# A change to a kernel

A Trainium2 kernel in Tile. Each change is traced through the code before it is run; then its result is given, and at the end why.

## The inputs

From the reference program:

~~~python
D_MODEL = 1024
BATCH = 1
SEQ = 256
DEPTH = 2
A_HEADS = 4
A_DK = 128
A_DV = 256
A_QK = A_HEADS * A_DK
A_V = A_HEADS * A_DV
GATE_SOFT_CAP = 15.0
B_HEADS = 8
B_DK = 128
B_DV = 128
B_WIDTH = B_HEADS * B_DK
CONV_K = 4
CHUNK = 64
D_FF = ((8 * D_MODEL // 3 + 255) // 256) * 256
DEEPNORM_ALPHA = (2.0 * DEPTH) ** 0.25
DEEPNORM_BETA = (8.0 * DEPTH) ** -0.25
LN_EPS = 1e-5
RMS_EPS = 1e-6
IN_SIZES = (A_QK, A_QK, A_V, A_V, A_HEADS, A_HEADS, 3 * B_WIDTH, B_WIDTH, B_HEADS, B_HEADS, D_MODEL, D_MODEL)
N_IN = sum(IN_SIZES)
SPLIT_POINTS = tuple(int(v) for v in np.cumsum(IN_SIZES)[:-1])
HEAD_DIM = 64
D_RNN = D_MODEL // 2
H_RNN = D_RNN // HEAD_DIM
RNN_BLOCK = D_RNN // H_RNN
CONV_W = 4
RG_C = 8.0
H_FOX = (D_MODEL // 2) // HEAD_DIM
FOX_W = H_FOX * HEAD_DIM
H_SB = D_MODEL // HEAD_DIM
SB_W = H_SB * HEAD_DIM
D_FF_2 = 11 * D_MODEL // 4
Q_BLOCK = 128
N_EVEN = (DEPTH + 1) // 2
N_ODD = DEPTH // 2
HY_IN = 2 * D_RNN + 3 * FOX_W + H_FOX
HY_MIX = D_RNN + FOX_W
def setup_inputs(seed=0):
    out = dict(first_inputs(seed))
    for name, value in second_inputs(seed + 1).items():
        if name != "x":
            out[name + "_2"] = value
    return out
def setup_inputs(seed=0):
    import zlib
    import numpy as np
    out = dict(_drawn_inputs(seed))
    spreads = {}
    factors = {'b_igate': 8.0,
     'g_mlstm_norm': 49.804,
     'g_gdn_norm': 8.0,
     'rg_conv_b_2': 3.22,
     'rg_gate_b_2': 23.084,
     'fox_qk_norm_2': 4.15}
    for name, (base, spread) in spreads.items():
        noise = np.random.default_rng([zlib.crc32(name.encode()), seed]).standard_normal(out[name].shape)
        drawn = base * np.exp(spread * noise) if base else spread * noise
        out[name] = jnp.asarray(drawn.astype(out[name].dtype))
    for name, factor in factors.items():
        out[name] = (out[name] * factor).astype(out[name].dtype)
    return out
~~~

## The kernel

This version passes the check below. Parts that the changes do not touch are left out, as marked.

~~~python
import math
from contextlib import ExitStack
import concourse.bass as bass
from concourse import mybir
from concourse.masks import make_identity
F32 = mybir.dt.float32
F32R = mybir.dt.float32r
BF16 = mybir.dt.bfloat16
AF = mybir.ActivationFunctionType
ALU = mybir.AluOpType
AX = mybir.AxisListType
PSUM = bass.MemoryType.PSUM
DRAM = bass.MemoryType.DRAM
P = 128
T = 256
D = 1024
KD = D // P
DFF = 2816
FFN_BLOCKS = [(512 * j, 512) for j in range(5)] + [(2560, 256)]
DEPTH = 2
ALPHA = (2.0 * DEPTH) ** 0.25
LN_EPS = 1e-5
RMS_EPS = 1e-6
NEG = -30000.0
def bc(ap, axis, n):
    a = ap.unsqueeze(axis)
    shape = list(a.shape)
    shape[axis] = n
    return a.to_broadcast(shape)
class Task:
    def __init__(self, gen):
        self.gen, self.due, self.after, self.done = gen, 0.0, (), False
class XT:
    def __init__(self, hl):
        self.hl, self.ready = hl, [None, None]
class Net:
    RAW_BUFS = 4
    W_BUFS = 8
    FFN_EXTRA = 6
    LATE = 1
    SB_EXTRA = 6
    SB_V = (1, 2)
    def __init__(self, tc, a, es):
# ... lines 44 to 48 left out
        self.cp = es.enter_context(tc.tile_pool(name="const", bufs=1))
        self.wp = es.enter_context(tc.tile_pool(name="weights", bufs=1))
        self.xp = es.enter_context(tc.tile_pool(name="xs", bufs=1))
        self.pp = es.enter_context(tc.tile_pool(name="psum", bufs=1, space=PSUM))
        self.dp = es.enter_context(tc.tile_pool(name="bounce", bufs=2, space=DRAM))
        self.x = []
        for m in range(2):
            t = self.cp.tile([P, D], F32, name=f"x{m}")
            nc.sync.dma_start(out=t, in_=a["x"][0, m * P:(m + 1) * P])
            self.x.append(t)
        self.consts()
    def spawn(self, gen):
        t = Task(gen)
        self.step(t)
        if not t.done:
            self.tasks.append(t)
        return t
    def step(self, t):
        was, self.pumping = self.pumping, True
        try:
            d = next(t.gen)
            t.after, d = d if isinstance(d, tuple) else ((), d)
            t.due = self.clock + d
        except StopIteration:
            t.done = True
        self.pumping = was
    def runnable(self, t):
        if t.after:
            if not all(o is None or o.done for o in t.after):
                return False
            t.after = ()
            t.due = max(t.due, self.clock)
        return t.due <= self.clock
    def pump(self):
        if self.pumping:
            return
        again = True
        while again:
            again = False
            for t in list(self.tasks):
                if self.runnable(t):
                    self.step(t)
                    again = True
            self.tasks = [t for t in self.tasks if not t.done]
    def wait(self, *ts):
        ts = [t for t in ts if t is not None]
        while not all(t.done for t in ts):
            self.pump()
            if all(t.done for t in ts):
                break
            self.clock = min(t.due for t in self.tasks if not t.after)
    def mm(self, out, lhsT, rhs, start=True, stop=True):
        n = 1
        for d in rhs.shape[1:]:
            n *= d
        self.clock += n * (4 if rhs.dtype == F32 else 1) / 2400.0
        self.nc.tensor.matmul(out, lhsT, rhs, start=start, stop=stop)
    def tp(self, out, src, ident=None):
        self.clock += src.shape[0] * 2 / 2400.0
        self.nc.tensor.transpose(out, src, self.ident if ident is None else ident)
    def pool(self, name, side=None):
        return self.tc.tile_pool(name=name, bufs=1, side=side, reuse_waits="tile")
    def banks(self, **n):
        self.nbanks = dict(n, pg=3)
        self.ph = self.tc.tile_pool(name="banks", bufs=1, space=PSUM, reuse_waits="tile")
        return self.ph
    def nm(self, s):
        self.n += 1
        return f"{s}_{self.n}"
    def tile(self, pool, shape, tag, bufs=1, dt=F32, pad=None):
        return pool.tile(shape, dt, tag=tag, bufs=bufs, name=self.nm(tag), padded_shape=pad)
    def ps(self, shape, tag="acc"):
        pool = self.pp if tag == "pg" else self.bp
        return self.tile(pool, shape, tag, self.nbanks[tag], pad=[P, 512] if len(shape) == 2 else None)
    def consts(self):
        nc, cp = self.nc, self.cp
        self.ident = cp.tile([P, P], F32, name="ident")
        make_identity(nc, self.ident)
        self.identr = cp.tile([P, P], F32R, name="identr")
        nc.vector.tensor_copy(self.identr, self.ident)
        self.triu = cp.tile([P, T], F32, name="triu")
        nc.vector.memset(self.triu, 1.0)
        nc.gpsimd.affine_select(self.triu, self.triu, [[1, T]], ALU.is_ge, 0.0, 0, -1)
        self.triur = cp.tile([P, T], F32R, name="triur")
# ... lines 133 to 135 left out
        with self.pool("masks") as mp:
            for name, step, cm, base in masks:
                tmp = mp.tile([P, P], F32, name=name + "_t")
                r = cp.tile([P, P], F32R, name=name)
# ... lines 140 to 143 left out
        blk = cp.tile([P, P // 16], F32, name="blk")
# ... lines 145 to 147 left out
        self.even, self.odd, self.nodd = (cp.tile([P, 1], F32, name=w) for w in ("even", "odd", "nodd"))
# ... lines 149 to 151 left out
        self.mhalf = cp.tile([P, 1], F32, name="mhalf")
        nc.vector.memset(self.mhalf, -0.5)
        self.zero = cp.tile([P, 1], F32, name="zero")
        nc.vector.memset(self.zero, 0.0)
    def wload(self, src, extra=None):
        nc = self.nc
        out = []
        kt, n = src.shape[0] // P, src.shape[1]
        src = src.rearrange("(k p) n -> p k n", p=P)
        kc = 1024 // n
        for k in range(0, kt, kc):
            w = min(kc, kt - k)
            raw = self.tile(self.wp, [P, w, n], "raw", self.RAW_BUFS, pad=[P, kc, n])
            nc.sync.dma_start(out=raw, in_=src[:, k:k + w])
            pool, bufs = extra[:2] if extra and k // kc >= extra[2] else (self.wp, self.W_BUFS)
            hi = self.tile(pool, [P, w, n], "hi", bufs, F32R, pad=[P, kc, n])
            lo = self.tile(pool, [P, w, n], "lo", bufs, F32R, pad=[P, kc, n])
            nc.scalar.copy(hi, raw)
            nc.vector.tensor_tensor(lo, raw, hi.bitcast(F32), op=ALU.subtract)
            out += [(hi[:, j], lo[:, j]) for j in range(w)]
        return out
    def ahead(self, n=None):
        n = len(self.later) if n is None else n
        self.early += [self.wload(s) for s in self.later[:n]]
        self.later = self.later[n:]
    def wfirst(self, src):
        return self.early.pop(0) if self.early else self.wload(src)
    def wsmall(self, srcs, tiles):
        nc = self.nc
        raw, hi, lo = tiles
        c = 0
        for s in srcs:
            nc.gpsimd.dma_start(out=raw[:, :, c:c + s.shape[1]], in_=s.rearrange("(k p) n -> p k n", p=P))
            c += s.shape[1]
        nc.vector.tensor_copy(hi, raw)
        nc.vector.tensor_tensor(lo, raw, hi.bitcast(F32), op=ALU.subtract)
        return [(hi[:, k], lo[:, k]) for k in range(KD)]
    def mm3(self, ps, a, b, start, stop):
        self.mm(ps, a[1], b[0], start=start, stop=False)
        self.mm(ps, a[0], b[0], start=False, stop=False)
        self.mm(ps, a[0], b[1], start=False, stop=stop)
        self.pump()
    def tok(self, xT, wk, m):
        self.wait(xT.ready[m])
        n = wk[0][0].shape[1]
        ps = self.ps([P, n], "pg")
        for k, w in enumerate(wk):
            xs = [t[:, k, m * P:(m + 1) * P] for t in xT.hl]
            self.mm3(ps, xs, w, k == 0, k == len(wk) - 1)
        return ps
    def feat(self, xT, wk, j):
        self.wait(*xT.ready)
        ps = self.ps([P, T], "pg")
        for k, w in enumerate(wk):
            ws = [t[:, j * P:(j + 1) * P] for t in w]
            self.mm3(ps, ws, [t[:, k] for t in xT.hl], k == 0, k == len(wk) - 1)
        return ps
    def feat2(self, xT, wk, j):
        self.wait(*xT.ready)
        ps = self.ps([P, 2, T], "pg")
        for i in range(2):
            for k, w in enumerate(wk):
                ws = [t[:, (j + i) * P:(j + i + 1) * P] for t in w]
                self.mm3(ps[:, i], ws, [t[:, k] for t in xT.hl], k == 0, k == len(wk) - 1)
        return ps
    def to_T(self, src, nblk, m, xT, kb, scale=None, delay=0.0, tag="tr"):
        yield delay
        for q in range(0, nblk, 4):
            nb = min(4, nblk - q)
            ps = self.ps([P, 4, P], tag)
            for j in range(nb):
                self.tp(ps[:, j], src[:, (q + j) * P:(q + j + 1) * P])
            self.split(ps[:, :nb], [t[:, kb + q:kb + q + nb, m * P:(m + 1) * P] for t in xT.hl], scale)
            yield 1.0
    def split(self, ps, out, scale=None):
        nc = self.nc
        hi, lo = out
        if scale is None:
            nc.scalar.copy(hi, ps)
            nc.vector.tensor_tensor(lo, ps, hi.bitcast(F32), op=ALU.subtract)
        else:
            nc.scalar.mul(hi, ps, scale)
            nc.vector.scalar_tensor_tensor(lo, ps, scale, hi.bitcast(F32), op0=ALU.mult, op1=ALU.subtract)
    def new_T(self, pool=None, tag="xT"):
        return XT([self.tile(pool or self.xp, [P, KD, T], tag + s, dt=F32R) for s in ("h", "l")])
    def rsqrt(self, out, v, scale=None, eps=None):
        nc = self.nc
        if scale is not None:
            nc.vector.tensor_scalar(out, v, scale, eps, op0=ALU.mult, op1=ALU.add)
        else:
            nc.vector.tensor_scalar(out, v, eps, None, op0=ALU.add)
        shape = list(out.shape)
        mh = self.mhalf[:shape[0], 0:1]
        if len(shape) == 3:
            mh = mh.unsqueeze(2)
        nc.gpsimd.tensor_tensor(out, out, mh.to_broadcast(shape), op=ALU.pow)
    def bcast_row(self, pool, src, tag, n):
        t = self.tile(pool, [P, n], tag)
        self.nc.gpsimd.dma_start(out=t, in_=src.partition_broadcast(P))
        return t
    def layernorm(self, m, g, b, fp):
        nc = self.nc
        x = self.x[m]
        st = self.tile(fp, [P, 2, 6], "lnst", 2)
        for n in range(2):
            nc.vector.bn_stats(out=st[:, n], in_=x[:, n * 512:(n + 1) * 512])
        mv = self.tile(fp, [P, 2], "lnmv", 2)
        nc.vector.bn_aggr(out=mv, in_=st)
        rs = self.tile(fp, [P, 1], "lnrs", 2)
# ... lines 261 to 265 left out
    def next_input(self, rms, fp):
        nc = self.nc
        xT = self.new_T()
        g = None if rms is None else self.bcast_row(fp, rms, "rmsg", D)
        def fill(m, delay):
            if g is None:
                xT.ready[m] = self.spawn(self.to_T(self.x[m], KD, m, xT, 0, delay=delay, tag="pg"))
                return
            xn = self.tile(self.wp, [P, D], "raw", self.RAW_BUFS)
            ms = self.tile(fp, [P, 1], "ms", 2)
            nc.scalar.activation(xn, self.x[m], AF.Square, accum_out=ms)
            self.rsqrt(ms, ms, 1.0 / D, RMS_EPS)
            for n in range(2):
                c = slice(n * 512, (n + 1) * 512)
                nc.vector.scalar_tensor_tensor(xn[:, c], self.x[m][:, c], ms, g[:, c], op0=ALU.mult, op1=ALU.mult)
            xT.ready[m] = self.spawn(self.to_T(xn, KD, m, xT, 0, delay=delay + 4.0, tag="pg"))
        return xT, fill
    def x_T(self):
        xT = self.new_T()
        for m in range(2):
            xT.ready[m] = self.spawn(self.to_T(self.x[m], KD, m, xT, 0, tag="pg"))
        return xT
    def ffn(self, xT, w_up, w_down, finish, fp):
# ... lines 289 to 292 left out
        def down(j, m, st):
            hT, dw = st
            self.wait(hT.ready[m])
            kt = FFN_BLOCKS[j][1] // P
            for k in range(kt):
                hs = [t[:, k, m * P:(m + 1) * P] for t in hT.hl]
                for n in range(2):
                    self.mm3(acc[m][n], hs, dw[n][k], j == 0 and k == 0, j == nb - 1 and k == kt - 1)
        sts = []
        for j, (c0, w) in enumerate(FFN_BLOCKS):
            gw, uw = [self.wfirst(w_up[:, c:c + w]) for c in (c0, DFF + c0)]
            hT = XT([self.tile(fp, [P, 4, T], "hT" + s, 2, F32R) for s in ("h", "l")])
            if j == 0:
                for m in range(2):
                    sg = self.tile(fp, [P, 512], "sg", 2)
# ... lines 308 to 310 left out
            else:
                for i in range(0, w // P, 2):
                    pg, pu = [self.feat2(xT, ws, i) for ws in (gw, uw)]
                    sg = self.tile(fp, [P, 2, T], "sg", 2)
# ... lines 315 to 333 left out
            def fin(m, acc):
                nonlocal nxt
                for n in range(2):
                    xs = self.x[m][:, n * 512:(n + 1) * 512]
                    nc.vector.scalar_tensor_tensor(xs, xs, ALPHA, acc[n], op0=ALU.mult, op1=ALU.add)
                self.layernorm(m, g, b, fp)
                nxt = nxt or self.next_input(rms, fp)
                nxt[1](m, 7.0)
            self.ffn(xT, a["w_ffn_up"][l], a["w_ffn_down"][l], fin, fp)
        return nxt[0]
    def first_mix(self, l, xT):
        nc, a = self.nc, self.a
        w_in = a["w_in"][l]
        with self.pool("mix") as mp, self.banks(acc=3, tr=2) as self.bp:
            num = self.tile(mp, [P, 2, D], "num")
            og = self.tile(mp, [P, 2, D], "og")
            es = ExitStack()
            pa = es.enter_context(self.pool("gdn", "right"))
            with self.pool("mlstm") as pm:
# ... lines 353 to 358 left out
                t_0 = self.spawn(self.gdn_solve(0, gt, g0, og, pa))
                self.wait(t_a)
            eb = ExitStack()
            pm = eb.enter_context(self.pool("branches"))
            haT = self.mlstm_out(l, xT, w_in, gt, num, mp, pm)
            self.wait(t_0)
            g1 = self.gdn_keys(1, xT, w_in, gt, pa)
            self.gdn_vq(1, xT, w_in, gt, g1, pa)
            t_1 = self.spawn(self.gdn_solve(1, gt, g1, og, pa))
            y = self.tile(mp, [P, KD, T], "num")
            self.branch_a(l, xT, w_in, haT, y, mp)
            hbT = self.gdn_out(l, xT, w_in, gt, og, (t_0, t_1), mp, pm)
            self.wait(t_1)
            es.close()
            with self.pool("out", "right") as pb:
# ... lines 374 to 377 left out
    def gates(self, l, xT, w_in, mp, pa, pm):
        nc, a = self.nc, self.a
        V, S = nc.vector, nc.scalar
        mm = nc.tensor.matmul
        tl = self.tile
# ... lines 383 to 401 left out
        pf = self.few(xT, wsm, pa, "k2", 3)
# ... lines 403 to 413 left out
    def few(self, xT, wk, pool, tag, bufs):
        n = wk[0][0].shape[1]
        self.wait(*xT.ready)
        ps = self.ps([n, T], "pg")
        for k, w in enumerate(wk):
            self.mm3(ps, w, [t[:, k] for t in xT.hl], k == 0, k == KD - 1)
        f = self.tile(pool, [n, T], tag, bufs, pad=[P, T])
        self.nc.vector.tensor_copy(f, ps)
        return f
    def few_rows(self, f):
        n = f.shape[0]
        pt = self.ps([P, 2, n], "tr")
        for m in range(2):
            self.tp(pt[:, m], f[:, m * P:(m + 1) * P], self.ident[:n, :n])
        return pt
    def gate_chain(self, pf, bias, sm, coef, t, mp, pm):
        nc = self.nc
        V, S, mm = nc.vector, nc.scalar, self.mm
        yield 1.0
        V.tensor_tensor(sm, self.few_rows(pf), bc(bias, 1, 2), op=ALU.add)
# ... lines 434 to 461 left out
        ar = self.tile(mp, [4, T], "ga", 6, pad=[4, 512])
# ... lines 463 to 473 left out
    def softplus(self, out, x, pool, shape):
        nc = self.nc
        t = self.tile(pool, shape, "sp_t")
        nc.vector.scalar_tensor_tensor(t, x, -1.0, x, op0=ALU.mult, op1=ALU.max)
        nc.scalar.activation(t, t, AF.Exp, scale=-1.0)
        nc.scalar.activation(t, t, AF.Ln, bias=1.0)
        nc.vector.scalar_tensor_tensor(out, x, 0.0, t, op0=ALU.max, op1=ALU.add)
    def conv2silu(self, out, ps, cw, blk, pool):
        nc = self.nc
        w = [cw[:, j * 24 + blk:j * 24 + blk + 1] for j in range(4)]
        c = self.tile(pool, [P, T], "cv", 3)
        nc.scalar.mul(c, ps, w[3])
        for s in (1, 2, 3):
            nc.vector.scalar_tensor_tensor(c[:, s:], ps[:, :T - s], w[3 - s], c[:, s:], op0=ALU.mult, op1=ALU.add)
        nc.scalar.activation(out, c, AF.Tanh, scale=0.5)
        nc.vector.scalar_tensor_tensor(out, out, 1.0, c, op0=ALU.add, op1=ALU.mult)
    def gdn_keys(self, hg, xT, w_in, gt, pa):
        tl = self.tile
        g = dict(ktok=tl(pa, [P, 2, 4, P], "ktok"), ss=tl(pa, [P, 2, 4], "ss", 2), knT=tl(pa, [P, 4, T], "knT"))
        w = self.wload(w_in[:, 4104 + 512 * hg:4104 + 512 * hg + 512])
        ts = [self.spawn(self.key_rows(g, i, self.feat(xT, w, i), gt["cw"], 8 + 4 * hg + i, pa)) for i in range(4)]
        g["keys"] = self.spawn(self.gdn_inverse(hg, gt, g, ts, pa))
        return g
    def key_rows(self, g, i, ps, cw, blk, pa):
        S = self.nc.scalar
        k2 = self.tile(pa, [P, T], "k2", 3)
        self.conv2silu(k2, ps, cw, blk, pa)
        yield 3.5
        pt = self.ps([P, 2, P], "tr")
        for m in range(2):
            self.tp(pt[:, m], k2[:, m * P:(m + 1) * P])
        S.copy(g["ktok"][:, :, i], pt)
        junk = self.tile(pa, [P, P], "junk", 1, BF16)
        for m in range(2):
            S.activation(junk, pt[:, m], AF.Square, accum_out=g["ss"][:, m, i:i + 1])
    def gdn_inverse(self, hg, gt, g, ts, pa):
        nc = self.nc
        V, S, tl, mm = nc.vector, nc.scalar, self.tile, self.mm
# ... lines 512 to 514 left out
        E = g["E"] = tl(pa, [P, 2, 4, P], "E")
        U = g["U"] = tl(pa, [P, 2, 4, P], "U")
# ... lines 517 to 551 left out
        s1 = self.dp.tile([8, 8, 16, 16], F32, name=self.nm("s1"), tag="s1")
# ... lines 553 to 571 left out
        s2 = self.dp.tile([8, 8, 2, 16, 16], F32, name=self.nm("s2"), tag="s2")
        dma(out=s2.rearrange("b s t i c -> (b s) (t i c)"), in_=db.rearrange("p t i c -> p (t i c)"))
        C = tl(pa, [P, 8, 2, 16], "C")
# ... lines 575 to 579 left out
    def gdn_vq(self, hg, xT, w_in, gt, g, pa):
        tl = self.tile
        h0 = hg * 4
        g["vt"] = tl(pa, [P, 2, 4, P], "vt")
        w = self.wload(w_in[:, 5128 + 512 * hg:5128 + 512 * hg + 512])
        ts = [self.spawn(self.value_rows(g, i, self.feat(xT, w, i), gt["cw"], 16 + h0 + i, pa)) for i in range(4)]
        g["qT"] = tl(pa, [P, 4, T], "qT")
        g["fq"] = tl(pa, [P, 2, 4], "fq", 2)
        w = self.wload(w_in[:, 3080 + 512 * hg:3080 + 512 * hg + 512])
        ts += [self.spawn(self.query_norm(g, i, self.feat(xT, w, i), gt["cw"], h0 + i, pa)) for i in range(4)]
        g["vq"] = ts
    def value_rows(self, g, i, ps, cw, blk, pa):
        v2 = self.tile(pa, [P, T], "k2", 3)
        self.conv2silu(v2, ps, cw, blk, pa)
        yield 3.5
        pt = self.ps([P, 2, P], "tr")
        for m in range(2):
            self.tp(pt[:, m], v2[:, m * P:(m + 1) * P])
        self.nc.scalar.mul(g["vt"][:, :, i], pt, 0.5)
    def query_norm(self, g, i, ps, cw, blk, pa):
        qT = g["qT"]
        self.conv2silu(qT[:, i], ps, cw, blk, pa)
        q2 = self.tile(pa, [P, T], "k2", 3)
        self.nc.scalar.activation(q2, qT[:, i], AF.Square)
        yield 4.0
        pq = self.ps([P, 2], "tr")
        for m in range(2):
            self.mm(pq[:, m:m + 1], q2[:, m * P:(m + 1) * P], self.ones[:, 0:1])
        self.nc.vector.tensor_copy(g["fq"][:, :, i], pq)
    def doubling(self, g, m, pa):
        nc = self.nc
        V, S, tl, mm = nc.vector, nc.scalar, self.tile, self.mm
# ... lines 612 to 617 left out
        Y = tl(pa, [P, 4, 32], "Yn", 2, pad=[P, 4, 64])
# ... lines 619 to 621 left out
        py = self.ps([P, 4, 16])
# ... lines 623 to 637 left out
        py = self.ps([P, 4, 32])
# ... lines 639 to 641 left out
        Y = tl(pa, [P, 4, 32], "Yn", 2, pad=[P, 4, 64])
# ... lines 643 to 662 left out
        py = self.ps([P, 4, 64])
        for i in range(4):
            mm(py[hi, i], U[lo, i, hi], c64[lo, 1, i])
        Y = tl(pa, [P, 4, 64], "Yn", 2)
# ... lines 667 to 676 left out
        V, S, tl, mm = nc.vector, nc.scalar, self.tile, self.mm
# ... lines 678 to 680 left out
        ts = [self.spawn(self.doubling(g, m, pa)) for m in range(2)]
# ... lines 682 to 739 left out
    def mlstm_v(self, xT, w_in, pm):
        nc = self.nc
        va = self.tile(pm, [P, 2, 4, T + 1], "va")
        nc.vector.memset(va[:, :, :, T:T + 1], 1.0)
        ws = [self.wfirst(w_in[:, 1024 + 512 * n:1536 + 512 * n]) for n in range(2)]
        for m in range(2):
            for n, w in enumerate(ws):
                nc.scalar.copy(va[:, m, 2 * n:2 * n + 2, :T], self.tok(xT, w, m).rearrange("p (h c) -> p h c", c=T))
        return va
    def mlstm_qk(self, xT, w_in, pm):
        qaT = self.tile(pm, [P, 4, T], "qaT")
        kaT = self.tile(pm, [P, 4, T], "kaT")
        for c0, dst, sc in ((0, qaT, P ** -0.5), (512, kaT, 1.0)):
            w = self.wload(w_in[:, c0:c0 + 512])
            for i in range(4):
                self.nc.scalar.mul(dst[:, i], self.feat(xT, w, i), sc)
        return qaT, kaT
    def mlstm(self, va, qaT, kaT, gt, num, mp, pa):
        nc = self.nc
        V, S, tl, mm = nc.vector, nc.scalar, self.tile, self.mm
# ... lines 760 to 763 left out
        for h in range(4):
# ... lines 765 to 770 left out
            W = tl(mp, [P, 384], "ga", 6, pad=[P, 512])
# ... lines 772 to 796 left out
    def gate(self, xT, wg, m, mp):
        t = self.tile(mp, [P, 512], "ga", 6)
        self.nc.scalar.activation(t, self.tok(xT, wg, m), AF.Tanh, scale=0.5)
        return t
    def mlstm_out(self, l, xT, w_in, gt, num, mp, pm):
        nc, a = self.nc, self.a
        V, tl = nc.vector, self.tile
        fh = gt["fh"]
        haT = self.new_T(pm, "haT")
        ts = []
        for n in range(2):
# ... lines 808 to 810 left out
            for m in range(2):
                t = self.gate(xT, w, m, mp)
                V.scalar_tensor_tensor(t, t, 1.0, gh, op0=ALU.add, op1=ALU.mult)
                for h in (2 * n, 2 * n + 1):
                    hs = slice(h * T, (h + 1) * T)
                    V.scalar_tensor_tensor(num[:, m, hs], num[:, m, hs], fh[:, m, h:h + 1],
                                           t[:, h * T - n * 512:(h + 1) * T - n * 512], op0=ALU.mult, op1=ALU.mult)
                ts.append(self.spawn(self.to_T(num[:, m, c], 4, m, haT, 4 * n, delay=2.6)))
        for m in range(2):
            haT.ready[m] = self.spawn(self.join(ts[m::2]))
        return haT
    def join(self, ts):
        yield tuple(ts), 0.0
    def gate2(self, xT, wg, i, mp):
        t = self.tile(mp, [P, 2, T], "ga", 6)
        self.nc.scalar.activation(t, self.feat2(xT, wg, i), AF.Tanh, scale=0.5)
        return t
    def branch_a(self, l, xT, w_in, haT, y, mp):
        nc, a = self.nc, self.a
        for n in range(2):
            wg = self.wload(w_in[:, 7192 + 512 * n:7704 + 512 * n])
            wb = self.wload(a["w_branch_a"][l][:, n * 512:(n + 1) * 512])
            for i in (0, 2):
                t = self.gate2(xT, wg, i, mp)
                j = 4 * n + i
                nc.vector.scalar_tensor_tensor(y[:, j:j + 2], t, 1.0, self.feat2(haT, wb, i), op0=ALU.add, op1=ALU.mult)
    def gdn_out(self, l, xT, w_in, gt, og, solved, mp, pm):
        nc, a = self.nc, self.a
        V, S, tl = nc.vector, nc.scalar, self.tile
# ... lines 840 to 842 left out
        hbT = self.new_T(pm, "haT")
        ts = []
        def rows(n, m, t3):
            yield (solved[n],), 0.0
            for i in range(4):
                h = 4 * n + i
                hs = slice(h * P, (h + 1) * P)
                V.scalar_tensor_tensor(og[:, m, hs], og[:, m, hs], fo[:, m, h:h + 1], t3[:, i], op0=ALU.mult, op1=ALU.mult)
            yield from self.to_T(og[:, m, n * 512:(n + 1) * 512], 4, m, hbT, 4 * n, delay=1.2)
        for n in range(2):
            w = self.wload(w_in[:, 6152 + 512 * n:6664 + 512 * n])
            for m in range(2):
                ps = self.tok(xT, w, m)
                t = tl(mp, [P, 512], "ga", 6)
                S.activation(t, ps, AF.Tanh, scale=0.5)
                V.scalar_tensor_tensor(t, t, 1.0, ps, op0=ALU.add, op1=ALU.mult)
                t3 = t.rearrange("p (h c) -> p h c", c=P)
                V.tensor_tensor(t3, t3, bc(gg, 1, 4), op=ALU.mult)
                ts.append(self.spawn(rows(n, m, t3)))
        for m in range(2):
            hbT.ready[m] = self.spawn(self.join(ts[m::2]))
        return hbT
    def branch_b(self, l, xT, w_in, hbT, y, mp, pb):
        nc, a = self.nc, self.a
        V = nc.vector
        yT = self.new_T(pb, "yT")
        wg = [self.wload(w_in[:, 8216 + 512 * n:8728 + 512 * n]) for n in range(2)]
        gs = [self.gate2(xT, wg[j // 2], 2 * (j % 2), mp) for j in range(4)]
        wb = [self.wload(a["w_branch_b"][l][:, n * 512:n * 512 + 512]) for n in range(2)]
        for j, t in enumerate(gs):
            V.scalar_tensor_tensor(t, t, 1.0, self.feat2(hbT, wb[j // 2], 2 * (j % 2)), op0=ALU.add, op1=ALU.mult)
            c = slice(2 * j, 2 * j + 2)
            V.tensor_tensor(t, t, y[:, c], op=ALU.add)
            self.split(t, [u[:, c] for u in yT.hl], 0.5)
            if j == 1:
                wo = self.wo_load(a["w_out"][l], pb, 4)
        return yT, wo
    def mix_out(self, l, yT, wo, pb):
        a, V = self.a, self.nc.vector
        g = self.bcast_row(pb, a["ln1_g"][l], "lng", D)
        b = self.bcast_row(pb, a["ln1_b"][l], "lnb", D)
        xT, fill = self.next_input(None, pb)
        def fin(m, ps):
            for n in range(2):
                xs = self.x[m][:, n * 512:(n + 1) * 512]
                V.scalar_tensor_tensor(xs, xs, ALPHA, ps[n], op0=ALU.mult, op1=ALU.add)
            self.layernorm(m, g, b, pb)
            fill(m, 7.0)
        self.mixed(yT, [(k, None) for k in range(KD)], wo, fin, 2, 2)
        return xT
    def run(self, phases, xT=None):
        self.later = phases[0][1]
        self.ahead()
        xT = xT or self.x_T()
        for i, (f, _) in enumerate(phases):
            self.later = list(phases[i + 1][1]) if i + 1 < len(phases) else []
            xT = f(xT)
    def ffn2(self, l, i, xT, rms, out=None):
        nc, a = self.nc, self.a
        with self.pool("ffn2") as fp, self.banks(acc=4, tr=1) as self.bp:
            nxt = None if out is not None else self.next_input(rms, fp)
            def fin(m, acc):
                for n in range(2):
                    c = slice(n * 512, (n + 1) * 512)
                    xs = self.x[m][:, c]
                    nc.vector.scalar_tensor_tensor(xs, acc[n], 0.5, xs, op0=ALU.mult, op1=ALU.add)
                    if nxt is None:
                        nc.sync.dma_start(out=out[0, m * P:(m + 1) * P, c], in_=xs)
                if nxt:
                    nxt[1](m, 2.0)
            self.ffn(xT, a["ffn_w_in_2"][l, i], a["ffn_w_out_2"][l, i], fin, fp)
            return nxt and nxt[0]
    def wo_load(self, w, fp, extra):
        return [self.wload(w[:, n * 512:(n + 1) * 512], (fp, extra, max(0, 8 - extra - 4 * n))) for n in range(2)]
    def mixed(self, yT, parts, wo, finish, late, first):
        self.ahead()
        ps = {}
        def run(m, n, ks):
            if (m, n) not in ps:
                ps[m, n] = self.ps([P, 512], "pg")
            for j in ks:
                k, task = parts[j]
                self.wait(task)
                self.mm3(ps[m, n], [t[:, k, m * P:(m + 1) * P] for t in yT.hl], wo[n][k], j == 0, j == KD - 1)
        order = ((0, 0), (0, 1), (1, 0), (1, 1))
        cut = KD - late
        for mn in order[:first]:
            run(*mn, range(cut))
        for j, (m, n) in enumerate(order):
            run(m, n, range(cut if j < first else 0, KD))
            if n:
                finish(m, [ps[m, 0], ps[m, 1]])
    def mixed_add(self, yT, parts, wo, rms, fp):
        xT, fill = self.next_input(rms, fp)
        def fin(m, ps):
            for n in range(2):
                xs = self.x[m][:, n * 512:(n + 1) * 512]
                self.nc.vector.tensor_tensor(xs, xs, ps[n], op=ALU.add)
            fill(m, 2.0)
        self.mixed(yT, parts, wo, fin, self.LATE, 3)
        return xT
    def pv(self, Pm, v, h, fp):
        pt = self.ps([P, 3, P], "tr")
        for j in range(3):
            self.tp(pt[:, j], Pm[:, j * P:(j + 1) * P])
        PT = self.tile(fp, [P, 3, P], "PT", 2)
        self.nc.scalar.copy(PT, pt)
        yield 1.2
        po = self.ps([P, 2, 64], "tr")
        vs = [v[:, m, h * 64:(h + 1) * 64] for m in range(2)]
        self.mm(po[:, 0], PT[:, 0], vs[0])
        self.mm(po[:, 1], PT[:, 1], vs[0], start=True, stop=False)
        self.mm(po[:, 1], PT[:, 2], vs[1], start=False, stop=True)
        return po
    def scores(self, ps, qT, kT, c, add):
        r = slice(64 * c, 64 * c + 64)
        for m, o in ((0, 0), (1, P)):
            n = (m + 1) * P
            self.mm(ps[:, o:o + n], qT[r, m * P:(m + 1) * P], kT[r, :n], start=True, stop=False)
            add(ps[:, o:o + n], m)
    def lanes(self, n, heads):
        ts = []
        for i, g in enumerate(heads):
            ts.append(self.spawn(self.chain(ts[i - n] if i >= n else None, g)))
        return ts
    def chain(self, before, g):
        yield (before,), 0.0
        yield from g
    def hybrid(self, l, xT, rms):
        nc, a, tl = self.nc, self.a, self.tile
        V, S = nc.vector, nc.scalar
        w_in = a["hy_w_in_2"][0]
        with self.pool("hyb") as fp, self.banks(z=2, tr=3) as self.bp:
            yT = self.new_T(fp, "yT")
            c = self.hy_consts(fp)
            v = tl(fp, [P, 2, 512], "v")
            ws = [self.wfirst(w_in[:, c:c + 512]) for c in (2048, 1024)]
            qk = [tl(fp, [P, 4, T], f"qkT{j}") for j in range(2)]
            ts = []
            for m in range(2):
                S.copy(v[:, m], self.tok(xT, ws[0], m))
                ts.append(self.spawn(self.qk_norm(self.tok(xT, ws[1], m), c["qkg"][:, 0:1], m, qk[0], fp)))
            xc = tl(fp, [P, 4, T], "xc")
            rc = c["rc"]
            w = self.wload(w_in[:, 0:512])
            for i in range(4):
                ps = self.feat(xT, w, i)
                S.activation(xc[:, i], ps, AF.Identity, scale=rc[:, 12 + i:13 + i], bias=rc[:, 16 + i:17 + i])
                for s in (1, 2, 3):
                    j = 3 - s
                    V.scalar_tensor_tensor(xc[:, i, s:], ps[:, :T - s], rc[:, 4 * j + i:4 * j + i + 1], xc[:, i, s:],
                                           op0=ALU.mult, op1=ALU.add)
            wf = self.wsmall([w_in[:, 2560:2568]], [tl(fp, [P, KD, 8], "f" + s, dt=d) for s, d in
                                                    (("r", F32), ("h", F32R), ("l", F32R))])
            pf = self.few(xT, wf, fp, "few", 1)
            nl = [tl(fp, [P, 2, 8], "nl" + s, dt=F32R) for s in ("h", "l")]
            t_f = self.spawn(self.fox_gates(pf, c["fb"], nl, fp))
            ga = tl(fp, [P, 4, T], "ga")
            lru = self.spawn(self.rglru(xc, c, fp))
            w = self.wload(w_in[:, 1536:2048])
            for m in range(2):
                ts.append(self.spawn(self.qk_norm(self.tok(xT, w, m), c["qkg"][:, 1:2], m, qk[1], fp)))
            yf = tl(fp, [P, 2, 512], "yf")
            self.wait(t_f, *ts)
            hs = self.lanes(3, [self.fox_head(h, qk, nl, v, yf, fp) for h in range(8)])
            fox = [self.spawn(self.pair_T(hs[2 * i:2 * i + 2], [yf[:, m, i * P:(i + 1) * P] for m in range(2)], yT, 4 + i))
                   for i in range(4)]
            w = self.wload(w_in[:, 512:1024])
            out = []
            for i in range(4):
                out.append(self.spawn(self.lru_out(i, self.feat(xT, w, i), lru, xc, ga, yT, fp)))
            parts = [(i, out[i]) for i in range(4)] + [(4 + i, fox[i]) for i in range(4)]
            return self.mixed_add(yT, parts, self.wo_load(a["hy_w_out_2"][0], fp, 2), rms, fp)
    def hy_consts(self, fp):
        nc, a, tl = self.nc, self.a, self.tile
        V = nc.vector
        rr = tl(fp, [32, P], "rr")
        for r0, nme, pat, n in ((0, "rg_conv_w_2", "j (b p) -> (j b) p", 16), (20, "rg_gate_b_2", "j (b p) -> (j b) p", 8)):
            nc.gpsimd.dma_start(out=rr[r0:r0 + n], in_=a[nme][0].rearrange(pat, p=P))
        for r0, nme in ((16, "rg_conv_b_2"), (28, "rg_lambda_2")):
            nc.gpsimd.dma_start(out=rr[r0:r0 + 4], in_=a[nme][0].rearrange("(b p) -> b p", p=P))
        pc = self.ps([P, 32], "tr")
        self.tp(pc, rr, self.ident[:32, :32])
        c = dict(rc=tl(fp, [P, 32], "rc"), hb=tl(fp, [P, 8], "hb"), sp4=tl(fp, [P, 4], "sp4"), nsp4=tl(fp, [P, 4], "nsp4"),
                 gw=tl(fp, [P, 2, 4, P], "gw"), qkg=tl(fp, [P, 2], "qkg"))
        rc, gw, qkg = c["rc"], c["gw"], c["qkg"]
        V.tensor_copy(rc, pc)
        V.tensor_scalar(c["hb"], rc[:, 20:28], 0.5, None, op0=ALU.mult)
        sp = tl(fp, [P, 4], "sp")
        nl = tl(fp, [P, 4], "nl")
        V.tensor_scalar(nl, rc[:, 28:32], -1.0, None, op0=ALU.mult)
        self.softplus(sp, nl, fp, [P, 4])
        V.tensor_scalar(c["sp4"], sp, 4.0, None, op0=ALU.mult)
        V.tensor_scalar(c["nsp4"], sp, -4.0, None, op0=ALU.mult)
        nc.gpsimd.memset(gw, 0.0)
        for g in range(2):
            for h in range(2):
                r = slice(64 * h, 64 * h + 64)
                src = a["rg_gate_w_2"][0, g].rearrange("(b c) i j -> c i b j", c=2)[h]
                nc.gpsimd.dma_start(out=gw[r, g, :, r], in_=src)
        for j in range(2):
            for h in range(2):
                nc.gpsimd.dma_start(out=qkg[64 * h:64 * h + 64, j:j + 1],
                                    in_=a["fox_qk_norm_2"][0, j].rearrange("(d o) -> d o", o=1))
        V.tensor_scalar(qkg[:, 0:1], qkg[:, 0:1], 0.125, None, op0=ALU.mult)
        c["fb"] = self.bcast_row(fp, a["fox_fgate_b_2"][0], "fb", 8)
        return c
    def fox_gates(self, pf, fb, nl, fp):
        V = self.nc.vector
        nlf = self.tile(fp, [P, 2, 8], "nlf")
        yield 1.0
        V.tensor_tensor(nlf, self.few_rows(pf), bc(fb, 1, 2), op=ALU.add)
        V.tensor_scalar(nlf, nlf, -1.0, None, op0=ALU.mult)
        self.softplus(nlf, nlf, fp, [P, 2, 8])
        V.tensor_copy(nl[0], nlf)
        V.tensor_tensor(nl[1], nlf, nl[0].bitcast(F32), op=ALU.subtract)
    def qk_norm(self, ps, g, m, nT, fp):
        nc, tl = self.nc, self.tile
        sq = tl(fp, [P, 8, 64], "sq", 2)
        p3 = ps.rearrange("p (h c) -> p h c", c=64)
        nc.scalar.activation(sq, p3, AF.Square)
        st = tl(fp, [P, 8], "qst", 2)
        nc.vector.tensor_reduce(st, sq, axis=AX.X, op=ALU.add)
        self.rsqrt(st, st, 1.0 / 64, RMS_EPS)
        nc.vector.tensor_tensor(sq, p3, bc(st, 2, 64), op=ALU.mult)
        yield 4.0
        pt = self.ps([P, 4, P], "tr")
        sf = sq.rearrange("p h c -> p (h c)")
        for i in range(4):
            self.tp(pt[:, i], sf[:, i * P:(i + 1) * P])
        nc.scalar.mul(nT[:, :, m * P:(m + 1) * P], pt, g)
        yield 1.0
    def fox_head(self, h, qk, nl, v, yf, fp):
        nc, tl, mm = self.nc, self.tile, self.mm
        V, S = nc.vector, nc.scalar
        pz = self.ps([P, 384], "z")
        def add(ps, m):
            for t in nl:
                mm(ps, t[:, 0, h:h + 1].to_broadcast([P, P]), self.triur[:, :(m + 1) * P], start=False, stop=False)
                if m:
                    mm(ps[:, P:], t[:, 1, h:h + 1].to_broadcast([P, P]), self.triur[:, :P], start=False, stop=False)
            mm(ps[:, m * P:], self.identr, self.neg_l, start=False, stop=True)
        self.scores(pz, qk[0][:, h // 2], qk[1][:, h // 2], h % 2, add)
        mx = tl(fp, [P, 2], "mx", 3)
        sm = tl(fp, [P, 2], "smx", 3)
        Pm = tl(fp, [P, 384], "Pm", 3)
        for m, (o, n) in enumerate(((0, P), (P, T))):
            V.tensor_reduce(mx[:, m:m + 1], pz[:, o:o + n], axis=AX.X, op=ALU.max, negate=True)
        for m, (o, n) in enumerate(((0, P), (P, T))):
            S.activation(Pm[:, o:o + n], pz[:, o:o + n], AF.Exp, bias=mx[:, m:m + 1], accum_out=sm[:, m:m + 1])
        V.reciprocal(sm, sm)
        yield 2.6
        po = yield from self.pv(Pm, v, h, fp)
        V.tensor_tensor(yf[:, :, h * 64:(h + 1) * 64], po, bc(sm, 2, 64), op=ALU.mult)
    def pair_T(self, heads, ys, yT, kb):
        yield tuple(heads), 0.6
        pt = self.ps([P, 2, P], "tr")
        for m in range(2):
            self.tp(pt[:, m], ys[m])
        self.split(pt.rearrange("p m t -> p (m t)"), [t[:, kb] for t in yT.hl])
        yield 1.0
    def rglru(self, xc, c, fp):
        nc, tl, mm = self.nc, self.tile, self.mm
        V, S = nc.vector, nc.scalar
        aa = tl(fp, [P, 4, T], "aa")
        bb = tl(fp, [P, 4, T], "bb")
        gw, hb, sp4, nsp4 = (c[k] for k in ("gw", "hb", "sp4", "nsp4"))
        yield 2.0
        for i in range(4):
            tr = tl(fp, [P, T], "tr_", 2)
            ps = self.ps([P, 2, T], "tr")
            for g in range(2):
                mm(ps[:, g], gw[:, g, i], xc[:, i])
            S.activation(tr, ps[:, 0], AF.Tanh, scale=0.5, bias=hb[:, i:i + 1])
            ti = tl(fp, [P, T], "ti", 2)
            S.activation(ti, ps[:, 1], AF.Tanh, scale=0.5, bias=hb[:, 4 + i:5 + i])
            V.scalar_tensor_tensor(xc[:, i], ti, 1.0, xc[:, i], op0=ALU.add, op1=ALU.mult)
            S.activation(aa[:, i], tr, AF.Exp, scale=nsp4[:, i:i + 1], bias=nsp4[:, i:i + 1])
            S.activation(bb[:, i], tr, AF.Tanh, scale=sp4[:, i:i + 1], bias=sp4[:, i:i + 1])
            S.activation(tr, aa[:, i], AF.Square)
            V.scalar_tensor_tensor(bb[:, i], tr, 1.0, bb[:, i], op0=ALU.add, op1=ALU.mult)
            yield 2.0
        S.activation(bb, bb, AF.Sqrt, scale=0.25)
        yield 2.0
        for i in range(4):
            V.tensor_tensor(bb[:, i], bb[:, i], xc[:, i], op=ALU.mult)
            V.tensor_tensor_scan(xc[:, i], aa[:, i], bb[:, i], 0.0, op0=ALU.mult, op1=ALU.add)
            yield 1.0
    def lru_out(self, i, ps, lru, xc, ga, yT, fp):
        nc = self.nc
        V, S = nc.vector, nc.scalar
        g2 = self.tile(fp, [P, T], "g2", 2)
# ... lines 1135 to 1137 left out
        S.activation(g2, g2, AF.Tanh, scale=math.sqrt(2.0 / math.pi))
        V.scalar_tensor_tensor(ga[:, i], g2, 1.0, ps, op0=ALU.add, op1=ALU.mult)
        yield (lru,), 0.0
        V.scalar_tensor_tensor(ga[:, i], xc[:, i], 0.5, ga[:, i], op0=ALU.mult, op1=ALU.mult)
        self.split(ga[:, i], [t[:, i] for t in yT.hl])
        yield 1.0
    def stick(self, l, xT, rms):
        nc, a, tl = self.nc, self.a, self.tile
        V, S = nc.vector, nc.scalar
        w_in = a["sb_w_qkv_2"][0]
        with self.pool("stick") as fp, self.banks(z=2, tr=3) as self.bp:
            self.tc.keep_in_program_order(S.preload_act_table_set("natural_log_exp_and_others"))
            yT = self.new_T(fp, "yT")
            one = tl(fp, [P, T], "one")
            V.memset(one, 1.0)
            v = tl(fp, [P, 2, D], "v")
            wv, wq = [self.wfirst(w_in[:, c:c + 512]) for c in (2048, 0)]
            wk = self.wload(w_in[:, 1024:1536], (fp, self.SB_EXTRA, 0))
            for m in range(2):
                S.copy(v[:, m, :512], self.tok(xT, wv, m))
            wv = self.wload(w_in[:, 2560:])
            heads, parts = [], []
            for hc in range(2):
                for i in range(4):
                    pr = 4 * hc + i
                    if pr in self.SB_V:
                        m = self.SB_V.index(pr)
                        S.copy(v[:, m, 512:], self.tok(xT, wv, m))
                        if m:
                            wq2 = self.wload(w_in[:, 512:1024], (fp, self.SB_EXTRA, 2))
                    if pr == 4:
                        wq, wk = wq2, self.wload(w_in[:, 1536:2048])
                    qT = tl(fp, [P, T], "qT", 3)
                    kT = tl(fp, [P, T], "kT", 3)
                    S.mul(qT, self.feat(xT, wq, i), 0.125)
                    S.copy(kT, self.feat(xT, wk, i))
                    ys = tl(fp, [P, 2, 2, 64], "ys", 3)
                    for c in range(2):
                        before = heads[-3] if len(heads) > 2 else None
                        heads.append(self.spawn(self.chain(before, self.stick_head(2 * pr + c, qT, kT, v, ys, one, fp))))
                    parts.append((pr, self.spawn(self.pair_T(heads[-2:], [ys[:, m].rearrange("p c d -> p (c d)")
                                                                         for m in range(2)], yT, pr))))
            return self.mixed_add(yT, parts, self.wo_load(a["sb_w_out_2"][0], fp, self.SB_EXTRA), rms, fp)
    def stick_head(self, h, qT, kT, v, ys, one, fp):
        nc, tl, mm = self.nc, self.tile, self.mm
        V, S = nc.vector, nc.scalar
        yield 0.6
        pz = self.ps([P, 384], "z")
        def add(ps, m):
            mm(ps[:, m * P:], self.identr, self.neg_ls, start=False, stop=True)
        self.scores(pz, qT, kT, h % 2, add)
        t = tl(fp, [P, 384], "t", 3)
        S.activation(t, pz, AF.Abs)
        S.activation(t, t, AF.Exp, scale=-1.0)
        S.activation(t, t, AF.Ln, bias=1.0)
        V.scalar_tensor_tensor(t, pz, 0.0, t, op0=ALU.max, op1=ALU.add)
        R = tl(fp, [P, 384], "R", 3)
# ... lines 1195 to 1200 left out
        po = yield from self.pv(R, v, h, fp)
        V.tensor_copy(ys[:, :, h % 2], po)
def program(net, a, out):
    up = lambda w: [w[:, :512], w[:, DFF:DFF + 512]]
    mix = lambda l: [a["w_in"][l][:, 1024 + 512 * n:1536 + 512 * n] for n in range(2)]
    phases = []
    for l in range(DEPTH):
        rms = a["ffn_norm_2"][0, 0] if l == DEPTH - 1 else None
        phases.append((lambda x, l=l: net.first_mix(l, x), mix(l)))
        phases.append((lambda x, l=l, rms=rms: net.first_ffn(l, x, rms), up(a["w_ffn_up"][l])))
    for l in range(DEPTH):
        w = [up(a["ffn_w_in_2"][l, i]) for i in range(2)]
        phases.append((lambda x, l=l: net.ffn2(l, 0, x, a["mix_norm_2"][l]), w[0]))
        if l % 2 == 0:
            hw = a["hy_w_in_2"][0]
            phases.append((lambda x, l=l: net.hybrid(l, x, a["ffn_norm_2"][l, 1]), [hw[:, 2048:2560], hw[:, 1024:1536]]))
        else:
            sw = a["sb_w_qkv_2"][0]
            phases.append((lambda x, l=l: net.stick(l, x, a["ffn_norm_2"][l, 1]), [sw[:, 2048:2560], sw[:, :512]]))
        if l < DEPTH - 1:
            phases.append((lambda x, l=l: net.ffn2(l, 1, x, a["ffn_norm_2"][l + 1, 0]), w[1]))
        else:
            phases.append((lambda x, l=l: net.ffn2(l, 1, x, None, out), w[1]))
    return phases
def tile_net(tc, a, out):
    with ExitStack() as es:
        net = Net(tc, a, es)
        net.run(program(net, a, out))
_INS = ["x", "w_in", "b_igate", "b_fgate", "g_mlstm_norm", "conv_w", "a_log", "dt_bias", "g_gdn_norm", "w_branch_a",
        "w_branch_b", "w_out", "ln1_g", "ln1_b", "w_ffn_up", "w_ffn_down", "ln2_g", "ln2_b", "ffn_norm_2",
        "ffn_w_in_2", "ffn_w_out_2", "mix_norm_2", "hy_w_in_2", "rg_conv_w_2", "rg_conv_b_2", "rg_gate_w_2",
        "rg_gate_b_2", "rg_lambda_2", "fox_fgate_b_2", "fox_qk_norm_2", "hy_w_out_2", "sb_w_qkv_2", "sb_w_out_2"]
_OUTS = [((1, 256, 1024), "float32")]
def kernel(**inputs):
# ... lines 1235 to 1240 left out
    for name in _INS:
        arr = _np.ascontiguousarray(inputs[name])
        arrays[f"in_{name}_dram"] = arr
        args[name] = nc.dram_tensor(f"in_{name}_dram", arr.shape, mybir.dt.from_np(arr.dtype), kind="ExternalInput").ap()
    shape, dtype = _OUTS[0]
    out = nc.dram_tensor("out_0_dram", shape, mybir.dt.from_np(_np.dtype(dtype)), kind="ExternalOutput").ap()
    with _tile.TileContext(nc, schedule_with_timeline_sim=True) as tc:
        tile_net(tc, args, out)
    r = _run(nc, [arrays], core_ids=[0])
    return r.results[0]["out_0_dram"]
~~~

## The check

Each version is built for the chip and then run in the instruction-level simulator with its race detector on. The run must end, and the outputs must be finite and agree with the reference within bounds. A version can fail by a data race, a semaphore race, a deadlock, NaN or inf, wrong values, a read of memory that it has not written, or a refusal by the build. The simulator fills memory that was never written with NaN and refuses most reads of bytes that still belong to an earlier tile. Tile gives a tile its slot at its first write; tiles of one tag take their slots in the order in which the code first writes them, while other ready work may be reordered; a deadlock over slots is found when the kernel is built.

## Change 1, to the kernel above

~~~diff
--- before.py
+++ after.py
@@ -976,12 +976,18 @@
             yT = self.new_T(fp, "yT")
             c = self.hy_consts(fp)
             v = tl(fp, [P, 2, 512], "v")
-            ws = [self.wfirst(w_in[:, c:c + 512]) for c in (2048, 1024)]
+            ws = [self.wfirst(w_in[:, c:c + 512]) for c in (1024, 1536)]
+            wf = self.wsmall([w_in[:, 2560:2568]], [tl(fp, [P, KD, 8], "f" + s, dt=d) for s, d in
+                                                    (("r", F32), ("h", F32R), ("l", F32R))])
             qk = [tl(fp, [P, 4, T], f"qkT{j}") for j in range(2)]
             ts = []
             for m in range(2):
-                S.copy(v[:, m], self.tok(xT, ws[0], m))
-                ts.append(self.spawn(self.qk_norm(self.tok(xT, ws[1], m), c["qkg"][:, 0:1], m, qk[0], fp)))
+                for j in range(2):
+                    ts.append(self.spawn(self.qk_norm(self.tok(xT, ws[j], m), c["qkg"][:, j:j + 1], m, qk[j], fp)))
+            pf = self.few(xT, wf, fp, "few", 1)
+            nl = [tl(fp, [P, 2, 8], "nl" + s, dt=F32R) for s in ("h", "l")]
+            ts.append(self.spawn(self.fox_gates(pf, c["fb"], nl, fp)))
+            yf = tl(fp, [P, 2, 512], "yf")
             xc = tl(fp, [P, 4, T], "xc")
             rc = c["rc"]
             w = self.wload(w_in[:, 0:512])
@@ -992,21 +998,18 @@
                     j = 3 - s
                     V.scalar_tensor_tensor(xc[:, i, s:], ps[:, :T - s], rc[:, 4 * j + i:4 * j + i + 1], xc[:, i, s:],
                                            op0=ALU.mult, op1=ALU.add)
-            wf = self.wsmall([w_in[:, 2560:2568]], [tl(fp, [P, KD, 8], "f" + s, dt=d) for s, d in
-                                                    (("r", F32), ("h", F32R), ("l", F32R))])
-            pf = self.few(xT, wf, fp, "few", 1)
-            nl = [tl(fp, [P, 2, 8], "nl" + s, dt=F32R) for s in ("h", "l")]
-            t_f = self.spawn(self.fox_gates(pf, c["fb"], nl, fp))
+                if i == 0:
+                    self.wait(*ts)
+                    has_v = Task(None)
+                    hs = self.lanes(3, [self.fox_head(h, qk, nl, v, has_v, yf, fp) for h in range(8)])
+            fox = [self.spawn(self.pair_T(hs[2 * i:2 * i + 2], [yf[:, m, i * P:(i + 1) * P] for m in range(2)], yT, 4 + i))
+                   for i in range(4)]
             ga = tl(fp, [P, 4, T], "ga")
             lru = self.spawn(self.rglru(xc, c, fp))
-            w = self.wload(w_in[:, 1536:2048])
+            w = self.wload(w_in[:, 2048:2560])
             for m in range(2):
-                ts.append(self.spawn(self.qk_norm(self.tok(xT, w, m), c["qkg"][:, 1:2], m, qk[1], fp)))
-            yf = tl(fp, [P, 2, 512], "yf")
-            self.wait(t_f, *ts)
-            hs = self.lanes(3, [self.fox_head(h, qk, nl, v, yf, fp) for h in range(8)])
-            fox = [self.spawn(self.pair_T(hs[2 * i:2 * i + 2], [yf[:, m, i * P:(i + 1) * P] for m in range(2)], yT, 4 + i))
-                   for i in range(4)]
+                S.copy(v[:, m], self.tok(xT, w, m))
+            has_v.done = True
             w = self.wload(w_in[:, 512:1024])
             out = []
             for i in range(4):
@@ -1072,7 +1075,7 @@
             self.tp(pt[:, i], sf[:, i * P:(i + 1) * P])
         nc.scalar.mul(nT[:, :, m * P:(m + 1) * P], pt, g)
         yield 1.0
-    def fox_head(self, h, qk, nl, v, yf, fp):
+    def fox_head(self, h, qk, nl, v, has_v, yf, fp):
         nc, tl, mm = self.nc, self.tile, self.mm
         V, S = nc.vector, nc.scalar
         pz = self.ps([P, 384], "z")
@@ -1092,6 +1095,7 @@
             S.activation(Pm[:, o:o + n], pz[:, o:o + n], AF.Exp, bias=mx[:, m:m + 1], accum_out=sm[:, m:m + 1])
         V.reciprocal(sm, sm)
         yield 2.6
+        yield (has_v,), 0.0
         po = yield from self.pv(Pm, v, h, fp)
         V.tensor_tensor(yf[:, :, h * 64:(h + 1) * 64], po, bc(sm, 2, 64), op=ALU.mult)
     def pair_T(self, heads, ys, yT, kb):
@@ -1213,7 +1217,7 @@
         phases.append((lambda x, l=l: net.ffn2(l, 0, x, a["mix_norm_2"][l]), w[0]))
         if l % 2 == 0:
             hw = a["hy_w_in_2"][0]
-            phases.append((lambda x, l=l: net.hybrid(l, x, a["ffn_norm_2"][l, 1]), [hw[:, 2048:2560], hw[:, 1024:1536]]))
+            phases.append((lambda x, l=l: net.hybrid(l, x, a["ffn_norm_2"][l, 1]), [hw[:, 1024:1536], hw[:, 1536:2048]]))
         else:
             sw = a["sb_w_qkv_2"][0]
             phases.append((lambda x, l=l: net.stick(l, x, a["ffn_norm_2"][l, 1]), [sw[:, 2048:2560], sw[:, :512]]))
~~~

### Trace

1. Hunks in order.
 - `hybrid` start: `ws` becomes columns 1024 and 1536. `wsmall` for `wf` (tiles `fr`, `fh`, `fl`) moves up. Four `qk_norm` tasks (tags `sq`, `qst`, two slots each) are spawned in a row. `few`, `nl`, `fox_gates` and `yf` move above `xc`.
 - `xc` loop: after `i == 0` there is a `wait(*ts)`, a `has_v = Task(None)`, and the eight heads are spawned (tags `z`, `mx`, `smx`, `Pm`, `PT`, `tr`). `pair_T` tasks follow the loop.
 - After `rglru`: the weight loaded becomes 2048:2560, `v` is filled, and `has_v.done = True` is set.
 - `fox_head`: gains the parameter `has_v` and `yield (has_v,), 0.0` before `pv`.
 - `program`: the prefetch list becomes 1024:1536, 1536:2048.

2. Do prefetched weights match their consumers? `wfirst` pops `early` in order. The list is `[hw[:, 1024:1536], hw[:, 1536:2048]]` and `ws` asks for `(1024, 1536)`. In the old code 1024 went with `qkg[:, 0:1]` and `qk[0]`, 1536 with `qkg[:, 1:2]` and `qk[1]`, 2048 with `v`. The new `ws[j]`, `qkg[:, j:j + 1]`, `qk[j]` keep those pairs, and 2048:2560 feeds `v`. The comprehension's `c` does not overwrite the dict `c`. Names and columns agree.

3. Weight slots. Each 1024x512 weight has kc = 2, so 4 chunks, and `W_BUFS` is 8. The two `ws` take 8. Columns 0:512 take the four of `ws[0]`, whose last reads are in `tok(xT, ws[0], 1)`, already emitted. Columns 2048 follow `ws[1]`; 512:1024 follow the four of 0:512 after the four `feat` calls. The sequence of loads has the same length and every reader precedes the next reuse.

4. `sq` with two slots and four tasks. Could the third `qk_norm` write `sq` while the first still has transposes to be emitted? A `tok` advances the clock by 24 x 512/2400 = 5.12. Task 1 is due 4.0 after its spawn, so its transposes are emitted inside the second `tok`. Task 2's are emitted inside the third, task 3's inside the fourth. At each third-on write both older tiles already have their readers emitted. The `pg` tile `ps` is read by the Square and the multiply before the first yield, so three `pg` slots suffice.

5. First reads by the heads. `fox_head` reads `qk` and `nl`. `ts` now holds the four `qk_norm` tasks and the `fox_gates` task, and `self.wait(*ts)` stands before `self.lanes`. `fox_gates` reads `pf` from `few`, whose weights `wf` come from `wsmall` above. `c["fb"]` and `qkg` are filled in `hy_consts`. `self.wait` replaces the removed `self.wait(t_f, *ts)`; nothing waited for earlier is dropped.

6. `v`: who writes it before `pv`? The reads `v[:, m, h * 64:(h + 1) * 64]` come after `yield (has_v,), 0.0`. `step` stores `(has_v,)` in `t.after`, and `runnable` refuses while `has_v.done` is false. `has_v.done = True` comes after both `S.copy(v[:, m], ...)`. The copies thus precede the reads in the trace, and Tile's read-after-write tracking orders the engines.

7. Can the Python loop `wait` stall on a task that is never in `self.tasks`? Between the spawn of the heads and `has_v.done`, the calls are `feat` and `tok`, which wait only on `xT.ready`. Both entries finished during the first `tok` calls, so the `while` ends at once and `min` over an empty set is not reached. `pair_T` tasks hang on `hs`, and nothing waits for them before `mixed`. By then `has_v` is done, and `pump` clears `after` before `min` is taken.

8. Parked heads. Lanes of 3: heads 0, 1, 2 run to the `has_v` yield and hold `Pm` and `smx`, three slots each. Head 3 waits on head 0 through `chain`. `pz` (tag `z`, 2 slots) is last read by the exponentials in its own step, so no parked head retains a `z` bank.

9. Release of the parked heads is the new timing. Before, heads were staggered by the matmul time of their score steps: the two fp32 scores alone cost 384 x 4/2400 = 0.64 each head. Now all three sit at the gate and the first `pump` in `feat` on columns 512:1024 steps all three. Each does three transposes, 3 x 128 x 2/2400 = 0.32. Head 0 writes `PT` slot 0 and is due 1.2 later, head 1 writes slot 1, and head 2 writes a third `PT` before head 0's `po` matmuls are emitted. `PT` has 2 slots. Does this lock?

10. Head 2's `S.copy(PT, pt)` needs the first `PT` released, which needs head 0's `po` matmul into `po[:, 0]` and the two into `po[:, 1]`. Those need `v` (written), `PT` 0 (written) and a `tr` slot. `tr` has 3: pt0, pt1 and pt2 take them; pt0 and pt1 free after the copies of `PT` 0 and 1, which wait for nothing. pt2 stays until head 2's copy. An `rglru` tile may come between and take one free slot; its Tanh readers depend on neither `PT` nor `v`. A slot remains for po0, its multiply into `yf` depends only on `po` and `sm`, then `PT` 0 frees and head 2 proceeds. The chain has no cycle.

11. That argument needs the scheduler to run the later-traced po0 matmuls while the `PT` copy is blocked. Within `PT`, order of first writes is kept and po0 is no `PT` write; within `tr`, po0 comes after pt2, whose transposes are not blocked. Matmuls are other ready work. The same shape is already in `mixed`: `self.ahead()` writes 8 weight chunks while 6 of `wo` hold the pool and their readers are traced only afterwards.

12. Later lanes. Head 3 starts once head 0 is done, so `Pm` slot 0 has all its readers emitted. `PT` of head 3 follows head 0's and head 1's readers in the trace. In `mixed`, `wait(task)` for parts 4 to 7 pumps the remaining heads; they use `z` and `tr`, not the three `pg` banks held there.

13. `rglru` starts after all four `xc` columns, as before, and `lru_out` still waits on `lru`; its hidden lines 1135 to 1137 touch nothing the diff alters. Tile shapes and tags of the pool are unchanged, so space does not grow. No instruction has a new operand kind; GpSimd still gets only SBUF operands.

14. Weighing: no unordered access or unwritten read was found, and the arithmetic is the same. The riskiest new effect is three heads meeting two `PT` slots at once; it closes because `self.mm(po[:, 0], PT[:, 0], vs[0])` and its companions need only a free `tr` slot. The riskiest new read, of `v`, is closed by `has_v.done = True` after the copies. The forecast is a pass, the leftover risk being a slot deadlock at build.

Verdict before the run: it passes the check (chance of passing: 87 in 100).

### Result

The version passed the check.

## Why change 1 passed

A near version read memory that it had not written, or went out of bounds:

~~~text
RuntimeError: Attempt to read data for sbuf tensor v_2246_14200 (id: 1810) accessed memory that's potentially conflicting with
  - sg_2195_13984 (line 119, 
~~~

From that version to this one:

~~~diff
--- before.py
+++ after.py
@@ -1001,5 +1001,6 @@
                 if i == 0:
                     self.wait(*ts)
-                    hs = self.lanes(3, [self.fox_head(h, qk, nl, v, yf, fp) for h in range(8)])
+                    has_v = Task(None)
+                    hs = self.lanes(3, [self.fox_head(h, qk, nl, v, has_v, yf, fp) for h in range(8)])
             fox = [self.spawn(self.pair_T(hs[2 * i:2 * i + 2], [yf[:, m, i * P:(i + 1) * P] for m in range(2)], yT, 4 + i))
                    for i in range(4)]
@@ -1009,4 +1010,5 @@
             for m in range(2):
                 S.copy(v[:, m], self.tok(xT, w, m))
+            has_v.done = True
             w = self.wload(w_in[:, 512:1024])
             out = []
@@ -1074,5 +1076,5 @@
         nc.scalar.mul(nT[:, :, m * P:(m + 1) * P], pt, g)
         yield 1.0
-    def fox_head(self, h, qk, nl, v, yf, fp):
+    def fox_head(self, h, qk, nl, v, has_v, yf, fp):
         nc, tl, mm = self.nc, self.tile, self.mm
         V, S = nc.vector, nc.scalar
@@ -1094,4 +1096,5 @@
         V.reciprocal(sm, sm)
         yield 2.6
+        yield (has_v,), 0.0
         po = yield from self.pv(Pm, v, h, fp)
         V.tensor_tensor(yf[:, :, h * 64:(h + 1) * 64], po, bc(sm, 2, 64), op=ALU.mult)
~~~

The order of emission was the weak point: the heads are now spawned inside the `xc` loop, while `v` is filled only after a later weight load, by `S.copy(v[:, m], self.tok(xT, w, m))`. Each head reads `v` in `pv` through `vs`. By the code's own rules, a head stops at `yield (has_v,), 0.0`, and `runnable` refuses it until `has_v.done = True`, which stands after both copies. The reads are therefore traced after the writes, and Tile can order them.

The near version has the heads without that gate. After `yield 2.6` a head needs only clock time: the three remaining `xc` `feat` calls advance it 2.56 each and the heads' own score matmuls more, so `pv` comes due before `v` is written. Its message names a read of `v_2246_14200` whose bytes conflict with `sg_2195_13984`, a tile of the tag `ffn` uses. The reading instruction is not named; likely it is a `po` matmul. The rule that decides is the check's: most reads of bytes still belonging to an earlier tile are refused.

The gate lets three heads into `pv` at once with two `PT` slots. That holds because head 0's `po` needs only a `tr` slot, freed by the first two `PT` copies. A chip run was not run.

The trace in hindsight. The forecast was right. Step 6 decided it, naming `has_v.done = True` after both copies; the near version's message confirms that this read was the real risk. The recounted figures hold: 5.12 per `tok`, 0.64 for a head's two fp32 scores, 0.32 for three transposes, 6 `wo` chunks against 8 prefetched. Step 11 rested on an assumption about the scheduler's freedom, and step 13 guessed at left-out lines of `lru_out` ("touch nothing the diff alters"). The pass settles the slot doubt of steps 9 to 11 for this build: three heads on two `PT` slots did not deadlock.

To carry over. When consumers run as clock-driven tasks and are spawned before their operand is filled, check that they wait on a flag set after the filling writes, not on a delay; then check what the tasks held at that flag do to slots when released together.
